# A change to a kernel

A Trainium2 kernel in raw Bass. Each change is traced through the code before it is run; then its result is given, and at the end why.

## The inputs

From the reference program:

~~~python
D_MODEL = 1024
BATCH = 1
SEQ = 512
DEPTH = 2
ATT_WIDTH = D_MODEL // 2
ATT_DIM = 64
ATT_HEADS = ATT_WIDTH // ATT_DIM
ATT_KV_HEADS = 2
KV_WIDTH = ATT_KV_HEADS * ATT_DIM
ROPE_DIM = ATT_DIM // 4
ROPE_THETA = 500000.0
CMP_BLOCK = 32
CMP_STRIDE = 16
SEL_BLOCK = 64
SEL_TOPK = 16
WINDOW = 512
Q_BLOCK = 128
FORCE_BONUS = 1.0e4
M_WIDTH = D_MODEL - ATT_WIDTH
M_HEADS = 4
M_DIM = M_WIDTH // M_HEADS
M_CHUNK = 64
M_CONV = 4
D_FF = ((8 * D_MODEL // 3 + 127) // 128) * 128
FFN_CONV = 3
RMS_EPS = 1e-6
IN_SIZES = (ATT_WIDTH, KV_WIDTH, KV_WIDTH, KV_WIDTH, KV_WIDTH, KV_WIDTH, KV_WIDTH,
            3 * ATT_HEADS, 2 * M_WIDTH, M_WIDTH, 2 * M_HEADS, M_WIDTH)
IN_COLS = sum(IN_SIZES)
kernel_name = 'hybrid_nsa_mlstm_convffn_adaln'
_drawn_inputs = setup_inputs
def setup_inputs(seed: int = 0) -> dict:
    key = jax.random.key(seed)
    ks = jax.random.split(key, 24)
    n = jax.random.normal
    L_ = DEPTH
    x = n(ks[0], (BATCH, SEQ, D_MODEL), jnp.float32)
    c = n(ks[1], (BATCH, D_MODEL), jnp.float32)
    offset = jax.random.randint(ks[2], (BATCH, 1), 0, 4096, dtype=jnp.int32)
    positions = offset + jnp.arange(SEQ, dtype=jnp.int32)[None, :]
    f_bias = jnp.linspace(3.0, 6.0, M_HEADS, dtype=jnp.float32)[None, :] + 0.1 * n(ks[3], (L_, M_HEADS))
    i_bias = 0.1 * n(ks[4], (L_, M_HEADS))
    return {
        'x': x,
        'c': c,
        'positions': positions,
        'norm1_g': 1.0 + 0.05 * n(ks[5], (L_, D_MODEL)),
        'norm2_g': 1.0 + 0.05 * n(ks[6], (L_, D_MODEL)),
        'ada_w': n(ks[7], (L_, D_MODEL, 6 * D_MODEL)) * (0.5 * D_MODEL ** -0.5),
        'ada_b': 0.02 * n(ks[8], (L_, 6 * D_MODEL)),
        'w_in': n(ks[9], (L_, D_MODEL, IN_COLS)) * D_MODEL ** -0.5,
        'cmp_pos': 0.1 * n(ks[10], (L_, 2, CMP_BLOCK, ATT_DIM)),
        'cmp_w1': n(ks[11], (L_, 2, CMP_BLOCK * ATT_DIM, ATT_DIM)) * (CMP_BLOCK * ATT_DIM) ** -0.5,
        'cmp_w2': n(ks[12], (L_, 2, ATT_DIM, ATT_DIM)) * ATT_DIM ** -0.5,
        'att_norm_g': 1.0 + 0.05 * n(ks[13], (L_, ATT_WIDTH)),
        'm_conv_w': n(ks[14], (L_, M_CONV, 2 * M_WIDTH)) * M_CONV ** -0.5,
        'm_conv_b': 0.02 * n(ks[15], (L_, 2 * M_WIDTH)),
        'm_gate_b': jnp.concatenate([i_bias, f_bias], axis=-1),
        'm_norm_g': 1.0 + 0.05 * n(ks[16], (L_, M_WIDTH)),
        'w_out': n(ks[17], (L_, D_MODEL, D_MODEL)) * D_MODEL ** -0.5,
        'ffn_up': n(ks[18], (L_, D_MODEL, 2 * D_FF)) * D_MODEL ** -0.5,
        'ffn_conv_w': n(ks[19], (L_, FFN_CONV, D_FF)) * FFN_CONV ** -0.5,
        'ffn_conv_b': 0.02 * n(ks[20], (L_, D_FF)),
        'ffn_down': n(ks[21], (L_, D_FF, D_MODEL)) * D_FF ** -0.5,
        'final_g': 1.0 + 0.05 * n(ks[22], (D_MODEL,)),
    }
def setup_inputs(seed=0):
    import zlib
    import numpy as np
    out = dict(_drawn_inputs(seed))
    spreads = {}
    factors = {'norm2_g': 2.8, 'att_norm_g': 3.295, 'm_conv_b': 8.0, 'm_norm_g': 3.756, 'ffn_conv_b': 8.0}
    for name, (base, spread) in spreads.items():
        noise = np.random.default_rng([zlib.crc32(name.encode()), seed]).standard_normal(out[name].shape)
        drawn = base * np.exp(spread * noise) if base else spread * noise
        out[name] = __import__('jax').numpy.asarray(drawn.astype(out[name].dtype))
    for name, factor in factors.items():
        out[name] = (out[name] * factor).astype(out[name].dtype)
    return out
~~~

## The kernel

This version passes the check below. Parts that the changes do not touch are left out, as marked.

~~~python
from contextlib import ExitStack
import numpy as np
import concourse.bass as bass
from concourse import mybir
dt = mybir.dt
F32, F32R, BF16 = dt.float32, dt.float32r, dt.bfloat16
ALU = mybir.AluOpType
ACT = mybir.ActivationFunctionType
AX = mybir.AxisListType
P = 128
D = 1024
T = 512
L = 2
KD = D // P
TT = T // P
F = 2816
KF = F // P
NH, DH, NG = 8, 64, 2
R = NH // NG
MH, MD = 4, 128
MC, FC = 4, 3
HALF = 8
CB, CS = 32, 16
# ... lines 24 to 31 left out
PARS = [("ada_b", 48), ("norm1_g", KD), ("norm2_g", KD), ("m_conv_w", 4 * KD), ("cmp_pos", CB),
        ("ffn_conv_b", KF), ("m_conv_b", KD), ("ffn_conv_w", 3 * KF), ("att_norm_g", KD // 2),
        ("m_norm_g", KD // 2)]
AB, N1, N2, MW, CP, FB, MB, FW, MG = (sum(n for _, n in PARS[:i]) for i in range(9))
NPAR = sum(n for _, n in PARS)
U_QKV, U_MV, U_MO, U_MQK, U_OUT, U_UP, U_DOWN, UNITS = 0, 6, 8, 10, 14, 18, 40, 52
SLOT = 2048
RAW, HI = 3, 2
AUNITS = 24
ARING = 4
# ... lines 42 to 44 left out
LOW = 32
PB = 6
# ... lines 47 to 56 stand in the diff
AOUT = 20
# ... lines 58 to 62 left out
    before = [v for v in range(u) if slot_of(v) == slot_of(u)]
    return before[-1] + 1 if before else max(v for v in range(UNITS) if slot_of(v) == slot_of(u)) - UNITS + 1
def build(nc, x, c, positions, norm1_g, norm2_g, ada_w, ada_b, w_in, cmp_pos, cmp_w1, cmp_w2,
# ... lines 66 to 68 left out
    with ctx:
        cursor = [16512]
        def place(name, shape, dtype=F32, at=None):
            size = int(np.prod(shape[1:])) * (2 if dtype == BF16 else 4)
            if at is None:
                at = cursor[0]
                cursor[0] += (size + 31) // 32 * 32
            return nc.alloc_sbuf_tensor_at(name, shape, dtype, offset=at)
# ... lines 77 to 83 stand in the diff
        w_raw = place("w_raw", [P, RAW, SLOT])
# ... lines 85 to 91 left out
        craw = [sq[:], hm[:, 2, :], late_craw[:, 0, :], late_craw[:, 1, :]]
        ident = place("ident", [P, P])
        pick = place("pick", [P, MH], F32R)
        identb = place("identb", [P, P], BF16)
        tri = place("tri", [P, P], BF16)
        triT = place("triT", [P, P], BF16)
        ones = place("ones", [P, P])
# ... lines 99 to 103 left out
        par = place("par", [P, NPAR])
        cact = place("cact", [P, KD])
        mod = place("mod", [P, 48])
        am = place("am", [P, 2, KD])
# ... lines 108 to 113 stand in the diff
        union = cursor[0]
# ... lines 115 to 120 left out
            def place(self, name, shape, dtype=F32):
                size = (int(np.prod(shape[1:])) * 4 + 31) // 32 * 32
                t = place(name, shape, dtype, at=self.at)
                self.at += size
                assert self.at <= self.stop, (name, self.at - self.stop)
                return t
# ... lines 127 to 129 left out
        qk = place("qk", [P, NJ, T], F32R, at=tok_at)
        mw = place("mw", [P, 3, T], at=tok_at)
        mws = place("mws", [P, 2, W_ALL], at=tok_at + 3 * T * 4)
        v_sw = mix.place("v_sw", [P, TT, 2, NG, DH + 1])
        v_m = mix.place("v_m", [P, TT, MH, MD + 1])
        mixt_at = mix.at
        mixt = mix.place("mixt", [P, TT, D])
# ... lines 137 to 139 left out
        mqk = mix.place("mqk", [P, 2 * MH, T])
        xab = place("xab", [P, 4, 2, CS // 2 * NCP], at=mqk_at)
        w1 = place("w1", [P, 2, CB // 2, DH], at=mqk_at + 8192)
        arow = mix.place("arow", [P, T], F32R)
        late = mix.at
        pt = mix.place("pt", [P, 2, 2, T])
# ... lines 146 to 162 left out
        over = place("over", [P, TT, HALF], at=late + 4096 + 64 + 320)
# ... lines 164 to 171 stand in the diff
        hidv = att.place("hidv", [DH, NG, 4, NCP])
        kcmp = att.place("kcmp", [P, NG, NCP])
        vcmp = att.place("vcmp", [P, NG, R, DH])
# ... lines 175 to 182 stand in the diff
        ssq2 = att.place("ssq2", [P, TT, NH + MH])
        sqj = att.place("sqj", [P, MD])
# ... lines 185 to 187 left out
        psum = ctx.enter_context(nc.psum_tensor("psum", [P, 8, T], F32))
        bank = [psum[:, i, :] for i in range(8)]
        def sem(name):
            return ctx.enter_context(nc.semaphore(name))
# ... lines 192 to 199 left out
        s_const, s_ang, s_sin = sem("s_const"), sem("s_ang"), sem("s_sin")
# ... lines 201 to 211 left out
        s_cv1, s_cv2, s_cv3 = sem("s_cv1"), sem("s_cv2"), sem("s_cv3")
        s_craw = sem("s_craw")
        s_rope = sem("s_rope")
        s_ift, s_ib, s_ln, s_rows, s_col, s_acol = (sem(n) for n in
                                                    ("s_ift", "s_ib", "s_ln", "s_rows", "s_col", "s_acol"))
        s_tp, s_thi, s_tev = sem("s_tp"), sem("s_thi"), sem("s_tev")
        s_hid, s_hids, s_cmp, s_cmpev = sem("s_hid"), sem("s_hids"), sem("s_cmp"), sem("s_cmpev")
        s_cS, s_csub, s_cexp, s_cT, s_cTev, s_cO, s_cev = (sem(n) for n in (
            "s_cS", "s_csub", "s_cexp", "s_cT", "s_cTev", "s_cO", "s_cev"))
# ... lines 221 to 228 stand in the diff
        s_rt2, s_mixa, s_mixm = sem("s_rt2"), sem("s_mixa"), sem("s_mixm")
        s_mT, s_mhi, s_mlo = sem("s_mT"), sem("s_mhi"), sem("s_mlo")
        s_xu = sem("s_xu")
        s_y1, s_y2, s_z, s_fv, s_fhi, s_flo = (sem(n) for n in (
            "s_y1", "s_y2", "s_z", "s_fv", "s_fhi", "s_flo"))
        s_fin, s_yT, s_yev = sem("s_fin"), sem("s_yT"), sem("s_yev")
# ... lines 235 to 250 stand in the diff
            if t < TT - 1:
# ... lines 252 to 279 left out
        def _(sp):
# ... lines 281 to 310 left out
            def load_ada(j):
                sp.wait_ge(s_aused, EARLY)
                sp.dma_start(a_slot[j % ARING].rearrange("p (k n) -> p k n", k=KD // 2), ada_rows(0, j))\
                    .then_inc(s_a[j % ARING], 16)
# ... lines 315 to 323 stand in the diff
                    sp.wait_ge(s_aused, j - 5 + 1)
                sp.dma_start(a_out[i % 5].rearrange("p (k n) -> p k n", k=KD // 2), ada_rows(0, j))\
                    .then_inc(s_e[i], 16)
            def load_next(n):
                l, j = divmod(AOUT + n, AUNITS)
                for i in range(2):
                    if n == 0:
                        sp.wait_ge(s_mixm, MH)
# ... lines 332 to 374 left out
                def beside(step):
                    if l == 0 and step == 0:
                        load_next(0)
                    for n in range(1, NEXT):
                        if l == 0 and NEXT_LOAD[n] == step:
                            load_next(n)
# ... lines 381 to 393 left out
        def _(pool):
# ... lines 395 to 414 left out
            def low(l, u):
                pool.wait_ge(s_hi, l * UNITS + u + 1)
                g.tensor_tensor(w_lo[:, slot_of(u), :], w_raw[:, slot_of(u), :],
                                w_hi[:, u % HI, :].bitcast(F32), ALU.subtract).then_inc(s_lo, 1)
# ... lines 419 to 447 left out
            for l in range(L):
                pool.wait_ge(s_ss, 2 * l + 1)
                low_by_quarters(l, 1)
# ... lines 451 to 478 stand in the diff
# ... lines 479 to 504 left out
        def _(act):
# ... lines 506 to 532 left out
            def high(l, u, n=SLOT):
                r = slot_of(u)
                before = sum(slot_of(v) == r for v in range(u))
                per = sum(slot_of(v) == r for v in range(UNITS))
                act.wait_ge(s_w[r], l * (32 * per) + 32 * (before + 1))
                act.wait_ge(s_used, l * UNITS + u - 1 + CREDIT)
                s.activation(w_hi[:, u % HI, 0:n], w_raw[:, r, 0:n], ACT.Copy).then_inc(s_hi, 1)
# ... lines 540 to 566 left out
            for l in range(L):
# ... lines 568 to 584 left out
                for u in range(U_OUT):
# ... lines 586 to 592 left out
                    if u == U_MV + 1:
                        for t in range(TT):
# ... lines 595 to 605 stand in the diff
                        for t in range(TT):
                            projected(act, l, 0, t)
                            s.activation(tok[:, 0:NH, t, :].rearrange("p h (s d) -> p h s d", s=2),
                                         bank[t].rearrange("p (h s d) -> p h s d", h=NH, s=1)
                                         .broadcast_to([P, NH, 2, DH]), ACT.Copy).then_inc(s_qev, 1)
# ... lines 611 to 618 stand in the diff
                                s.activation(craw[c8 - MH], bank[c8 % 4], ACT.Copy).then_inc(s_craw, 1)
                    if u == U_MQK:
# ... lines 621 to 627 left out
                    if u == U_MQK + 1:
# ... lines 629 to 633 left out
                        s.activation(fe[:], fe[:], ACT.Ln, bias=ones[0:MH, 0:1]).then_inc(s_ln, 1)
                        for t in range(TT):
# ... lines 636 to 671 stand in the diff
                                 scale=par[:, MG + c8:MG + c8 + 1]).then_inc(s_mhi, 1)
                for h in range(MH + 1):
                    if h < MH:
                        for j in range(TT):
# ... lines 676 to 680 left out
# ... lines 681 to 687 stand in the diff
# ... lines 688 to 730 left out
        def _(dve):
# ... lines 732 to 762 left out
# ... lines 763 to 768 stand in the diff
                                axis=AX.X, op=ALU.add).then_inc(s_ms, 1)
# ... lines 770 to 772 left out
                v.tensor_tensor(diag[:], ident[:].unsqueeze(1).broadcast_to([P, TT, P]),
                                ms[:].unsqueeze(2).broadcast_to([P, TT, P]), ALU.mult).then_inc(s_dg, 1)
# ... lines 775 to 878 left out
            for l in range(L):
# ... lines 880 to 948 left out
                for n in range(4):
# ... lines 950 to 979 stand in the diff
                for r in range(R):
# ... lines 981 to 993 left out
                for t in range(TT):
# ... lines 995 to 1016 stand in the diff
# ... lines 1017 to 1021 left out
                gates = gat[:].rearrange("p t (h b) -> p t h b", b=3)
# ... lines 1023 to 1028 left out
                for t in range(TT):
                    dve.wait_ge(s_cO, l * TT + t + 1)
                    v.tensor_tensor(mixt[:, t, 0:T].rearrange("p (h d) -> p h d", h=NH),
# ... lines 1032 to 1069 stand in the diff
                                           scalar=par[:, MG + c8:MG + c8 + 1], in1=h_hi[:, c8, :].bitcast(F32),
                                           op0=ALU.mult, op1=ALU.subtract).then_inc(s_mlo, 1)
                def head_out(h):
                    for e in range(2):
                        dve.wait_ge(s_mO, l * 8 + 2 * h + e + 1)
                        ps = bank[6 + e][:, 0:2 * (MD + 1)].rearrange("p (t d) -> p t d", t=2)
# ... lines 1076 to 1089 left out
                for h in range(MH):
                    for j in range(TT):
# ... lines 1092 to 1094 left out
                            dve.wait_ge(s_mO, l * 8 + 2 * (h - 1))
# ... lines 1096 to 1106 stand in the diff
                        dve.wait_ge(s_rt2, l * 2 + 1)
                        v.reciprocal(ssq2[:, :, 0:NH], ssq2[:, :, 0:NH])
                        dve.drain()
                        for t in range(TT):
                            o3 = mixt[:, t, 0:T].rearrange("p (h d) -> p h d", h=NH)
# ... lines 1112 to 1169 left out
        def _(pe):
# ... lines 1171 to 1298 left out
            for l in range(L):
# ... lines 1300 to 1365 left out
                def compressed_outputs(t):
                    pe.wait_ge(s_cTev, l * 2 + (2 if t >= 2 else t // 2 + 1))
                    for g in range(NG):
                        last = m(bank[C_BANK[t]][:, g * R * DH:(g + 1) * R * DH], pT[:, t, g, :],
                                 vcmp[:, g].rearrange("p r d -> p (r d)"), start=True, stop=True)
# ... lines 1371 to 1409 stand in the diff
                    for n in ((0,), (), (1, 2), (3, 4))[kk]:
# ... lines 1411 to 1414 left out
                def beside_mqk(i, kk):
# ... lines 1416 to 1431 left out
                    else:
# ... lines 1433 to 1442 stand in the diff
                token_unit(l, U_MO + 1, 512, beside_mo2)
                for i in range(4):
# ... lines 1445 to 1448 left out
                    else:
# ... lines 1450 to 1524 stand in the diff
                    if z >= 3:
                        pe.wait_ge(s_mWS, l * 16 + z - 2)
                    ps, bc = pair(z % 3)
                    m(ps[:, 0:n], mqk[:, MH + h, j * P:(j + 1) * P], mqk[:, h, j * P:T], start=True, stop=True)
                    m(bc[:, 0:n], pick[:, h:h + 1].broadcast_to([P, P]), arow[:, j * P:T], start=True, stop=False)
                    m(bc[:, 0:P], identb[:], triT[:], start=False, stop=True).then_inc(s_mS, 1)
# ... lines 1531 to 1543 left out
# ... lines 1544 to 1552 stand in the diff
# ... lines 1553 to 1651 left out
~~~

## The check

Each version is built for the chip and then run in the instruction-level simulator with its race detector on. The run must end, and the outputs must be finite and agree with the reference within bounds. A version can fail by a data race, a semaphore race, a deadlock, NaN or inf, wrong values, a read of memory that it has not written, or a refusal by the build. The simulator fills memory that was never written with NaN and refuses most reads of bytes that still belong to an earlier tile.

## Change 1, to the kernel above

~~~diff
--- before.py
+++ after.py
@@ -47,10 +47,17 @@
 NJ = 16
 J_K, J_X = 8, 12
 T_BANK = (4, 5, 7, 6)
-NW = NH * TT
-BH = 2
-NB = NH // BH
-BW = BH * TT
+BLOCKS = [(t, g) for t in range(TT) for g in range(NG)]
+NBLK = len(BLOCKS)
+STEPS = [(b, kb) for b, (t, g) in enumerate(BLOCKS) for kb in range(t + 1)]
+NZ = len(STEPS)
+FIRST = [STEPS.index((b, 0)) for b in range(NBLK)]
+LAST = [STEPS.index((b, t)) for b, (t, g) in enumerate(BLOCKS)]
+MAXES = [(b, h) for b in range(NBLK) for h in range(R)]
+WHOLE = 16
+NE = WHOLE + 2 * (len(MAXES) - WHOLE)
+MAX_A = {0: 16, 1: 17, 2: 18, 3: 19, 4: 20, 5: 22, 6: 23, 7: 24, 8: 26, 9: 27, 10: 28, 11: 29, 12: 30, 13: 31}
+MAX_B = {4: 21, 7: 25}
 W_OFF = [0, 512, 896, 1152]
 W_ALL = 1280
 AIN = 12
@@ -77,7 +84,8 @@
         xT = place("xT", [P, KD, T])
         qm = place("qm", [P, NH, T], F32R, at=cursor[0])
         h_hi = place("h_hi", [P, KD, T], F32R)
-        ot = place("ot", [DH + 1, 2, T], at=cursor[0])
+        t12 = place("t12", [P, 2, 2, R, DH], at=cursor[0])
+        sqb = place("sqb", [P, R, DH], at=cursor[0] + 4 * 4 * T)
         late_craw = place("late_craw", [P, 2, T], at=cursor[0] + 2 * 4 * T)
         h_lo = place("h_lo", [P, KD, T], F32R)
         raw_at = cursor[0]
@@ -108,6 +116,8 @@
         cos = place("cos", [P, TT, 2, HALF])
         sin = place("sin", [P, TT, 2, HALF])
         cmask = place("cmask", [P, TT, NCP])
+        branch = place("branch", [P, 2])
+        own = place("own", [P, R])
         gate_b = place("gate_b", [MH, L, 2])
         ada_at = cursor[0]
         a_raw = place("a_raw", [P, 2, SLOT])
@@ -164,8 +174,6 @@
         att = Region(ada_at, union)
         ib, fb, fe, brow = (att.place(n, [MH, T]) for n in ("ib", "fb", "fe", "brow"))
         mrow = fe
-        t12 = place("t12", [P, 2, 2, TT, DH], at=ada_at)
-        sqb = place("sqb", [P, TT, DH], at=ada_at + 4096)
         gat = att.place("gat", [P, TT, NGATE])
         csc = place("csc", [P, TT, NH, NCP], at=hm_at)
         hidk = att.place("hidk", [DH, NG, NCP])
@@ -175,8 +183,8 @@
         w2 = att.place("w2", [DH, 2, DH])
         cmx = att.place("cmx", [P, TT, NH])
         csum = att.place("csum", [P, TT, NH])
-        nmx = att.place("nmx", [P, NB, TT, BH, 2])
-        coef = att.place("coef", [P, 2, TT])
+        nmx = att.place("nmx", [P, NBLK, 2 * R])
+        coef = att.place("coef", [P, 2, R])
         acol = att.place("acol", [P, 2, TT, MH])
         den = att.place("den", [P, 2, 2])
         ssq = att.place("ssq", [P, TT, NH + MH])
@@ -221,8 +229,7 @@
         s_gat = sem("s_gat")
         s_S, s_nm, s_ST, s_exp, s_PV = (sem(n) for n in ("s_S", "s_nm", "s_ST", "s_exp", "s_PV"))
         s_nr, s_nrow = sem("s_nr"), sem("s_nrow")
-        s_qm0, s_qm = sem("s_qm0"), sem("s_qm")
-        s_oev, s_oT = sem("s_oev"), sem("s_oT")
+        s_qm = sem("s_qm")
         s_gated, s_comb, s_asq = sem("s_gated"), sem("s_comb"), sem("s_asq")
         s_mS, s_mW, s_mWS = sem("s_mS"), sem("s_mW"), sem("s_mWS")
         s_mO, s_mev = sem("s_mO"), sem("s_mev")
@@ -235,16 +242,13 @@
         block = ctx.enter_context(nc.Block())
         def pair(i):
             return bank[2 * i], bank[2 * i + 1]
-        CONV_AT = {3: MH, 5: MH + 2}
+        CONV_AT = {2: (MH, 2), 4: (MH, 1), 6: (MH, 0), 7: (MH + 2, 2), 9: (MH + 2, 1), 10: (MH + 2, 0)}
         C_BANK = (6, 7, 4, 5)
-        def score_bank(w):
-            return 4 if w < BW and w % 2 else 6
-        BESIDE, AHEAD = (0, 2, 3, 5, 7, 8, 8, 8, 8), (1, 0, 1, 1, 1, 0, 0, 0)
-        def beside(z):
-            b, i = z // BW + 1, z % BW
-            return range(b * BW + BESIDE[i], b * BW + BESIDE[i + 1]) if b < NB else range(0)
-        def done_beside(z):
-            return BW + sum(len(beside(i)) for i in range(z + 1))
+        def max_events(m):
+            return (m,) if m < WHOLE else (2 * m - WHOLE, 2 * m - WHOLE + 1)
+        def block_q(tile, b):
+            t, gr = BLOCKS[b]
+            return tile[:, gr * R:(gr + 1) * R, t * P:(t + 1) * P]
         def unit_used(eng, l, u):
             eng.wait_ge(s_used, l * UNITS + (u + 1 + CREDIT))
         def projected(eng, l, group, t):
@@ -315,9 +319,9 @@
             def load_out(j):
                 i = j - AIN
                 if i < 2:
-                    sp.wait_ge(s_ST, NW)
+                    sp.wait_ge(s_ST, NZ)
                 elif i == 2:
-                    sp.wait_ge(s_asq, NH)
+                    sp.wait_ge(s_asq, NBLK)
                 elif i < 5:
                     sp.wait_ge(s_mS, MH * TT)
                 else:
@@ -451,28 +455,27 @@
                 g.memset(v_sw[:, :, :, :, DH:DH + 1], 1.0)
                 g.memset(v_m[:, :, :, MD:MD + 1], 1.0)
                 pool.drain().then_inc(s_vone, 1)
-                for u in range(2, 16):
-                    if u == U_OUT + 1:
-                        unit_used(pool, l, U_OUT - 1)
-                        for h in range(BH, NH):
-                            q = qk[:, h, :].bitcast(F32)
-                            g.tensor_tensor(qm[:, h, :], q, ones[:, 0:1].broadcast_to([P, T]), ALU.mult)\
-                                .then_inc(s_qm, 1)
+                for u in range(2, 15):
                     if u in (4, 5):
                         low_part(l, u, 4 * 288)
                     else:
                         low(l, u)
-                for h in range(NH):
-                    pool.wait_ge(s_gated, l * NH + h + 1)
-                    o3 = mixt[:, :, h * DH:(h + 1) * DH]
+                unit_used(pool, l, U_OUT - 1)
+                for b in range(2, NBLK):
+                    g.tensor_tensor(block_q(qm, b), block_q(qk, b).bitcast(F32),
+                                    ones[:, 0:1].unsqueeze(2).broadcast_to([P, R, P]), ALU.mult).then_inc(s_qm, 1)
+                for b, (t, gr) in enumerate(BLOCKS):
+                    pool.wait_ge(s_gated, l * NBLK + b + 1)
+                    o3 = mixt[:, t, gr * R * DH:(gr + 1) * R * DH].rearrange("p (h d) -> p h d", h=R)
                     for br in range(2):
-                        g.tensor_tensor(o3, o3, t12[:, h % 2, br], ALU.add)
+                        g.tensor_tensor(o3, o3, t12[:, b % 2, br], ALU.add)
                         if br == 0:
                             pool.drain()
                     pool.drain()
-                    if h >= 1:
-                        pool.wait_ge(s_asq, l * NH + h)
+                    if b >= 1:
+                        pool.wait_ge(s_asq, l * NBLK + b)
                     g.tensor_tensor(sqb[:], o3, o3, ALU.mult).then_inc(s_comb, 1)
+                low(l, 15)
                 for q in range(4):
                     for c8 in (2 * q, 2 * q + 1):
                         if c8 < KD - 2:
@@ -595,11 +598,6 @@
                             projected(act, l, 3, t)
                             s.activation(v_m[:, t, :, 0:MD], bank[t].rearrange("p (h d) -> p h d", h=MH), ACT.Copy)\
                                 .then_inc(s_mvev, 1)
-                    if u == U_MQK + 3:
-                        act.wait_ge(s_col, l + 1)
-                        cols = bank[6][:, 0:2 * TT * MH].rearrange("p (i t h) -> p i t h", i=2, t=TT)
-                        s.activation(acol[:, 0], cols[:, 0], ACT.Copy)
-                        s.activation(acol[:, 1], cols[:, 1], ACT.Exp, scale=-1.0).then_inc(s_acol, 1)
                     if u < U_OUT - 1:
                         high(l, u + 2, n=width(u + 2))
                     if u == 1:
@@ -611,8 +609,8 @@
                     if u >= U_MQK:
                         unit_used(act, l, u)
                         if u == U_OUT - 1:
-                            s.activation(qm[:, 0:BH, :], qk[:, 0:BH, :].bitcast(F32), ACT.Copy)\
-                                .then_inc(s_qm0, 1)
+                            for b in range(2):
+                                s.activation(block_q(qm, b), block_q(qk, b).bitcast(F32), ACT.Copy)
                         for c8 in (2 * (u - U_MQK), 2 * (u - U_MQK) + 1):
                             conv_first(c8)
                             if c8 >= MH:
@@ -636,36 +634,33 @@
                             act.wait_ge(s_csub, l * TT + t + 1)
                             s.activation(csc[:, t], csc[:, t], ACT.Exp).then_inc(s_cexp, 1)
                 def max_rows(b):
-                    act.wait_ge(s_nr, l * NB + b + 1)
-                    if b:
-                        act.wait_ge(s_qm, l * (NH - BH) + BH * b)
-                    else:
-                        act.wait_ge(s_qm0, l + 1)
-                    s.activation(qm[DH:DH + 2, BH * b:BH * (b + 1), :], psum[DH:DH + 2, 6:6 + BH, :], ACT.Copy)\
-                        .then_inc(s_nrow, 1)
+                    act.wait_ge(s_nr, l * NBLK + b + 1)
+                    if b >= 2:
+                        act.wait_ge(s_qm, l * (NBLK - 2) + b - 1)
+                    rows = bank[4 + b if b < 2 else 2 * (FIRST[b] % 2)][DH:DH + 2 * R, 0:P]
+                    for h in range(R):
+                        last = s.activation(block_q(qm, b)[DH:DH + 2 * R, h, :], rows, ACT.Copy,
+                                            scale=own[DH:DH + 2 * R, h:h + 1])
+                    last.then_inc(s_nrow, 1)
+                act.drain()
                 max_rows(0)
-                def evacuate(h):
-                    act.wait_ge(s_PV, l * NW + TT * h + TT)
-                    if h:
-                        act.wait_ge(s_oT, l * NH + h)
-                    s.activation(ot[:], psum[0:DH + 1, 4:6, :], ACT.Copy).then_inc(s_oev, 1)
-                for z in range(NW):
-                    if z % TT == 1 and z > TT:
-                        evacuate(z // TT - 1)
-                    if z % BW == BW - 1 and z < NW - 1:
-                        max_rows(z // BW + 1)
-                    if z == 2:
-                        high(l, U_OUT + 1)
-                    if z == 20:
+                max_rows(1)
+                for z, (b, kb) in enumerate(STEPS):
+                    if z == 13:
                         for c8 in range(2, 2 * MH):
                             conv_silu(c8)
-                    n = (TT - z % TT) * P
-                    act.wait_ge(s_ST, l * NW + z + 1)
+                    if z == 15:
+                        high(l, U_OUT + 1)
+                    act.wait_ge(s_ST, l * NZ + z + 1)
                     if z >= 2:
-                        act.wait_ge(s_PV, l * NW + z - 1)
-                    s.activation(pt[:, z % 2, :, 0:n], psum[:, 2 * (z % 2):2 * (z % 2) + 2, 0:n], ACT.Exp)\
-                        .then_inc(s_exp, 1)
-                evacuate(NH - 1)
+                        act.wait_ge(s_PV, l * NZ + z - 1)
+                    s.activation(pt[:, z % 2], psum[:, 2 * (z % 2):2 * (z % 2) + 2, :], ACT.Exp).then_inc(s_exp, 1)
+                    if z + 2 < NZ and STEPS[z + 2][1] == 0:
+                        max_rows(STEPS[z + 2][0])
+                act.wait_ge(s_col, l + 1)
+                cols = bank[6][:, 0:2 * TT * MH].rearrange("p (i t h) -> p i t h", i=2, t=TT)
+                s.activation(acol[:, 0], cols[:, 0], ACT.Copy)
+                s.activation(acol[:, 1], cols[:, 1], ACT.Exp, scale=-1.0).then_inc(s_acol, 1)
                 def mixer_high(c8):
                     act.wait_ge(s_mT, l * KD + c8 + 1)
                     s.activation(h_hi[:, c8, :], bank[c8 % 4], ACT.Copy,
@@ -681,7 +676,7 @@
                             s.activation(mw[:, z % 3, 0:n], pair(z % 3)[1][:, 0:n], ACT.Exp,
                                          bias=acol[:, 0, j, h:h + 1]).then_inc(s_mW, 1)
                     if h == 1:
-                        act.wait_ge(s_asq, l * NH + NH)
+                        act.wait_ge(s_asq, l * NBLK + NBLK)
                         s.activation(ssq2[:, :, 0:NH], ssq[:, :, 0:NH], ACT.Sqrt, bias=eps[:, 0:1],
                                      scale=1.0 / DH).then_inc(s_rt2, 1)
                     if h == MH:
@@ -763,6 +758,11 @@
             for i in range(4):
                 last = v.tensor_copy(par_all[:, i, 0:tile_rows[i]], bank[7][:, i * P:i * P + tile_rows[i]])
             last.then_inc(s_pall, 1)
+            dve.wait_ge(s_const, 1)
+            v.tensor_reduce(out=branch[:], in_=ident[:, DH:DH + 2 * R].rearrange("p (h b) -> p b h", b=2),
+                            axis=AX.X, op=ALU.add)
+            v.tensor_reduce(out=own[:], in_=ident[:, DH:DH + 2 * R].rearrange("p (h b) -> p h b", b=2),
+                            axis=AX.X, op=ALU.add)
             def rstd(n):
                 dve.wait_ge(s_ss, n + 1)
                 v.tensor_reduce(out=ms[:], in_=bank[7][:, 0:3 * TT].rearrange("p (s t) -> p t s", t=TT),
@@ -950,30 +950,32 @@
                     dve.wait_ge(s_thi, l * (NJ - 4) + n + 1)
                     v.tensor_tensor(qk[0:DH, J_X + n, :], bank[T_BANK[n]][0:DH, :], qk[0:DH, J_K + n, :].bitcast(F32),
                                     ALU.subtract)
-                    row = DH + n // NG
-                    v.tensor_copy(qk[DH:P, J_X + n, :], ident[DH:P, row:row + 1].broadcast_to([DH, T]))\
+                    br = n // NG
+                    v.tensor_copy(qk[DH:P, J_X + n, :], branch[DH:P, br:br + 1].broadcast_to([DH, T]))\
                         .then_inc(s_tev, 1)
                 for h in range(NH):
                     dve.wait_ge(s_thi, l * (NJ - 4) + 4 + h + 1)
                     low = qk[DH:P, h, :]
                     v.scalar_tensor_tensor(out=low, in0=bank[T_BANK[h % 4]][DH:P, :], scalar=DH ** -0.5,
                                            in1=low.bitcast(F32), op0=ALU.mult, op1=ALU.subtract).then_inc(s_tev, 1)
+                def conv_tap(c0, k):
+                    sh = MC - 1 - k
+                    for c8 in (c0, c0 + 1):
+                        if k == 2 and c0 >= MH:
+                            dve.wait_ge(s_craw, l * MH + c8 - MH + 1)
+                        elif k == 2:
+                            dve.wait_ge(s_cv1, l * 2 * MH + c8 + 1)
+                        last = v.scalar_tensor_tensor(
+                            out=mqk[:, c8, sh:T], in0=(bank[c8 % 4] if c0 < MH else craw[c8 - MH])[:, 0:T - sh],
+                            scalar=par[:, MW + k * KD + c8:MW + k * KD + c8 + 1], in1=mqk[:, c8, sh:T],
+                            op0=ALU.mult, op1=ALU.add)
+                        if k == 0:
+                            last.then_inc(s_cv2, 1)
+                    if k:
+                        dve.drain()
                 def conv_rest(c0):
                     for k in (2, 1, 0):
-                        sh = MC - 1 - k
-                        for c8 in (c0, c0 + 1):
-                            if k == 2 and c0 >= MH:
-                                dve.wait_ge(s_craw, l * MH + c8 - MH + 1)
-                            elif k == 2:
-                                dve.wait_ge(s_cv1, l * 2 * MH + c8 + 1)
-                            last = v.scalar_tensor_tensor(
-                                out=mqk[:, c8, sh:T], in0=(bank[c8 % 4] if c0 < MH else craw[c8 - MH])[:, 0:T - sh],
-                                scalar=par[:, MW + k * KD + c8:MW + k * KD + c8 + 1], in1=mqk[:, c8, sh:T],
-                                op0=ALU.mult, op1=ALU.add)
-                            if k == 0:
-                                last.then_inc(s_cv2, 1)
-                        if k:
-                            dve.drain()
+                        conv_tap(c0, k)
                 conv_rest(0)
                 dve.wait_ge(s_cmp, l + 1)
                 v.tensor_copy(kcmp[:].rearrange("p g n -> p (g n)"), bank[5][:, 0:NG * NCP])
@@ -995,22 +997,6 @@
                     v.tensor_tensor(csc[:, t], csc[:, t], cmx[:, t, :].unsqueeze(2).broadcast_to([P, NH, NCP]),
                                     ALU.subtract).then_inc(s_csub, 1)
                 conv_rest(2)
-                dve.wait_ge(s_ln, l + 1)
-                one = ones[0:MH, 0:1].broadcast_to([MH, T])
-                v.scalar_tensor_tensor(out=fb[:], in0=fb[:], scalar=0.0, in1=fe[:], op0=ALU.min, op1=ALU.subtract)
-                dve.drain()
-                v.tensor_tensor_scan(brow[:], one, fb[:], 0.0, ALU.mult, ALU.add)
-                dve.drain()
-                v.tensor_tensor(ib[:], ib[:], brow[:], ALU.subtract)
-                dve.drain()
-                v.tensor_tensor_scan(fb[:], one, ib[:], -3.0e38, ALU.mult, ALU.max)
-                dve.drain()
-                v.tensor_tensor(mrow[:], brow[:], fb[:], ALU.add)
-                v.tensor_scalar(arow[0:MH, :], fb[:], -1.0, None, ALU.mult)
-                dve.drain()
-                v.scalar_tensor_tensor(out=arow[LOW:LOW + MH, :], in0=fb[:], scalar=-1.0,
-                                       in1=arow[0:MH, :].bitcast(F32), op0=ALU.mult, op1=ALU.subtract)
-                dve.drain().then_inc(s_rows, 1)
                 dve.wait_ge(s_cexp, l * TT + TT)
                 v.tensor_reduce(out=csum[:], in_=csc[:], axis=AX.X, op=ALU.add)
                 dve.drain()
@@ -1032,38 +1018,69 @@
                                     bank[C_BANK[t]].rearrange("p (h d) -> p h d", h=NH),
                                     csum[:, t, :].unsqueeze(2).broadcast_to([P, NH, DH]), ALU.mult)\
                         .then_inc(s_cev, 1)
-                def maxima(w):
-                    h, t = w // TT, w % TT
-                    b, n = score_bank(w), (t + 1) * P
-                    dve.wait_ge(s_S, l * NW + w + 1)
-                    v.tensor_reduce(out=nmx[:, h // BH, t, h % BH, :], in_=psum[:, b:b + 2, 0:n],
-                                    axis=AX.X, op=ALU.max, negate=True).then_inc(s_nm, 1)
-                for w in range(BW):
-                    maxima(w)
-                def gated(h):
-                    dve.wait_ge(s_oT, l * NH + h + 1)
-                    ps = psum[:, 6:8, 0:TT * (DH + 1)].rearrange("p b (t d) -> p b t d", t=TT)
+                def gate_scan():
+                    dve.wait_ge(s_ln, l + 1)
+                    one = ones[0:MH, 0:1].broadcast_to([MH, T])
+                    v.scalar_tensor_tensor(out=fb[:], in0=fb[:], scalar=0.0, in1=fe[:], op0=ALU.min, op1=ALU.subtract)
+                    dve.drain()
+                    v.tensor_tensor_scan(brow[:], one, fb[:], 0.0, ALU.mult, ALU.add)
+                    dve.drain()
+                    v.tensor_tensor(ib[:], ib[:], brow[:], ALU.subtract)
+                    dve.drain()
+                    v.tensor_tensor_scan(fb[:], one, ib[:], -3.0e38, ALU.mult, ALU.max)
+                    dve.drain()
+                    v.tensor_tensor(mrow[:], brow[:], fb[:], ALU.add)
+                    v.tensor_scalar(arow[0:MH, :], fb[:], -1.0, None, ALU.mult)
+                    dve.drain()
+                    v.scalar_tensor_tensor(out=arow[LOW:LOW + MH, :], in0=fb[:], scalar=-1.0,
+                                           in1=arow[0:MH, :].bitcast(F32), op0=ALU.mult, op1=ALU.subtract)
+                    dve.drain().then_inc(s_rows, 1)
+                def maxima(m):
+                    b, h = MAXES[m]
+                    t, gr = BLOCKS[b]
+                    n = (t + 1) * P
+                    for i, e in enumerate(max_events(m)):
+                        dve.wait_ge(s_S, l * NE + e + 1)
+                        if m < WHOLE:
+                            out, src = nmx[:, b, 2 * h:2 * h + 2], bank[6 + e % 2][:, 0:2 * n]\
+                                .rearrange("p (b n) -> p b n", b=2)
+                        else:
+                            out, src = nmx[:, b, 2 * h + i:2 * h + i + 1], bank[6 + e % 2][:, 0:n]
+                        v.tensor_reduce(out=out, in_=src, axis=AX.X, op=ALU.max, negate=True).then_inc(s_nm, 1)
+                for m in range(WHOLE):
+                    maxima(m)
+                def gated(b):
+                    t, gr = BLOCKS[b]
+                    dve.wait_ge(s_PV, l * NZ + LAST[b] + 1)
+                    ps = psum[:, 4:6, 0:R * (DH + 1)].rearrange("p b (h d) -> p b h d", h=R)
                     v.reciprocal(coef[:], ps[:, :, :, DH])
                     dve.drain()
-                    v.tensor_tensor(coef[:], coef[:], gates[:, :, h, 1:3].rearrange("p t b -> p b t"), ALU.mult)
+                    v.tensor_tensor(coef[:], coef[:],
+                                    gates[:, t, gr * R:(gr + 1) * R, 1:3].rearrange("p h b -> p b h"), ALU.mult)
                     dve.drain()
-                    if h >= 2:
-                        dve.wait_ge(s_comb, l * NH + h - 1)
-                    v.tensor_tensor(t12[:, h % 2], ps[:, :, :, 0:DH],
-                                    coef[:].unsqueeze(3).broadcast_to([P, 2, TT, DH]), ALU.mult)\
+                    if b >= 2:
+                        dve.wait_ge(s_comb, l * NBLK + b - 1)
+                    v.tensor_tensor(t12[:, b % 2], ps[:, :, :, 0:DH],
+                                    coef[:].unsqueeze(3).broadcast_to([P, 2, R, DH]), ALU.mult)\
                         .then_inc(s_gated, 1)
-                def squares(h):
-                    dve.wait_ge(s_comb, l * NH + h + 1)
-                    v.tensor_reduce(out=ssq[:, :, h], in_=sqb[:], axis=AX.X, op=ALU.add).then_inc(s_asq, 1)
-                for z in range(NW):
-                    for w in beside(z):
-                        maxima(w)
+                def squares(b):
+                    t, gr = BLOCKS[b]
+                    dve.wait_ge(s_comb, l * NBLK + b + 1)
+                    v.tensor_reduce(out=ssq[:, t, gr * R:(gr + 1) * R], in_=sqb[:], axis=AX.X, op=ALU.add)\
+                        .then_inc(s_asq, 1)
+                for z, (b, kb) in enumerate(STEPS):
+                    if z in MAX_A:
+                        maxima(MAX_A[z])
+                    if z == LAST[b]:
+                        gated(b)
+                    if z in MAX_B:
+                        maxima(MAX_B[z])
                     if z in CONV_AT:
-                        conv_rest(CONV_AT[z])
-                    if z % TT == 0 and z:
-                        gated(z // TT - 1)
-                        if z > TT:
-                            squares(z // TT - 2)
+                        conv_tap(*CONV_AT[z])
+                    if z == 14:
+                        gate_scan()
+                    if z == LAST[b] and b >= 1:
+                        squares(b - 1)
                 def mixer_low(c8):
                     dve.wait_ge(s_mhi, l * KD + c8 + 1)
                     v.scalar_tensor_tensor(out=h_lo[:, c8, :], in0=bank[c8 % 4],
@@ -1096,11 +1113,8 @@
                         v.scalar_tensor_tensor(out=mws[:, h % 2, W_OFF[j]:W_OFF[j] + n],
                                                in0=pair(z % 3)[0][:, 0:n], scalar=MSCALE, in1=mw[:, z % 3, 0:n],
                                                op0=ALU.mult, op1=ALU.mult).then_inc(s_mWS, 1)
-                        if z == 1:
-                            gated(NH - 1)
                         if z == 3:
-                            squares(NH - 2)
-                            squares(NH - 1)
+                            squares(NBLK - 1)
                         if j == 1 and h >= 1:
                             head_out(h - 1)
                     if h == 1:
@@ -1371,39 +1385,35 @@
                     last.then_inc(s_cO, 1)
                 def gate_columns():
                     pe.wait_ge(s_rows, l + 1)
-                    pe.wait_ge(s_cev, l * TT + 1)
+                    pe.wait_ge(s_nm, l * NE + NE)
                     for i, rows in enumerate((ib, mrow)):
                         for t in range(TT):
                             last = m(bank[6][:, i * 16 + t * MH:i * 16 + (t + 1) * MH],
                                      rows[:, t * P:(t + 1) * P], ident[0:MH, 0:MH], start=True, stop=True)
                     last.then_inc(s_col, 1)
-                def scores(w, after_head=None):
-                    h, t = w // TT, w % TT
-                    b, n = score_bank(w), (t + 1) * P
-                    if w == 0:
-                        pe.wait_ge(s_cev, l * TT + TT)
-                        pe.wait_ge(s_acol, l + 1)
-                    elif after_head is not None:
-                        pe.wait_ge(s_gated, l * NH + after_head + 1)
-                    elif w >= BW:
-                        if w == BW:
-                            pe.wait_ge(s_nrow, l * NB + 1)
-                        pe.wait_ge(s_nm, l * NW + w)
-                    elif w >= 2:
-                        pe.wait_ge(s_nm, l * NW + w - 1)
-                    for br in range(2):
-                        ps = bank[b + br]
-                        m(ps[:, 0:n], qk[:, h, t * P:(t + 1) * P], qk[:, J_K + 2 * br + h // R, 0:n],
-                          start=True, stop=False)
-                        last = m(ps[:, t * P:n], identb[:], tri[:], start=False, stop=True)
-                    last.then_inc(s_S, 1)
+                def maxima(n):
+                    b, h = MAXES[n]
+                    t, gr = BLOCKS[b]
+                    keys, q = (t + 1) * P, qk[:, gr * R + h, t * P:(t + 1) * P]
+                    for i, e in enumerate(max_events(n)):
+                        if e < 2:
+                            pe.wait_ge(s_cev, l * TT + TT)
+                        else:
+                            pe.wait_ge(s_nm, l * NE + e - 1)
+                        if n < WHOLE:
+                            ps = bank[6 + e % 2][:, 0:2 * keys].rearrange("p (b n) -> p b n", b=2)
+                            m(ps, q, qk[:, J_K + gr:J_K + gr + 3:2, 0:keys], start=True, stop=False)
+                            last = m(ps[:, :, t * P:keys], identb[:], tri[:].unsqueeze(1).broadcast_to([P, 2, P]),
+                                     start=False, stop=True)
+                        else:
+                            ps = bank[6 + e % 2]
+                            m(ps[:, 0:keys], q, qk[:, J_K + 2 * i + gr, 0:keys], start=True, stop=False)
+                            last = m(ps[:, t * P:keys], identb[:], tri[:], start=False, stop=True)
+                        last.then_inc(s_S, 1)
                 def max_rows(b):
-                    pe.wait_ge(s_nm, l * NW + (b + 1) * BW)
-                    for h in range(BH):
-                        for t in range(TT):
-                            last = m(bank[6 + h][DH:DH + 2, t * P:(t + 1) * P], nmx[:, b, t, h, :], ident[:],
-                                     start=True, stop=True)
-                    last.then_inc(s_nr, 1)
+                    pe.wait_ge(s_nm, l * NE + max_events(R * b + R - 1)[-1] + 1)
+                    m(bank[4 + b if b < 2 else 2 * (FIRST[b] % 2)][DH:DH + 2 * R, 0:P], nmx[:, b, :], ident[:],
+                      start=True, stop=True).then_inc(s_nr, 1)
                 def beside_mo1(kk):
                     if kk == 0:
                         gate_rows()
@@ -1433,10 +1443,8 @@
                         if kk in (1, 2):
                             compressed_outputs(2 * (kk - 1))
                             compressed_outputs(2 * (kk - 1) + 1)
-                        if kk == 3:
-                            gate_columns()
-                        for w in ((), (), (), (), (0,), (1,), (2, 3), (4, 5))[kk]:
-                            scores(w)
+                        for n in range(3 * kk - 9, 3 * kk - 6) if kk >= 3 else ():
+                            maxima(n)
                 token_unit(l, U_MV, 512, beside_ada(U_MV))
                 token_unit(l, U_MV + 1, 512, beside_ada(U_MV + 1))
                 token_unit(l, U_MO, 512, beside_mo1)
@@ -1450,75 +1458,56 @@
                         pe.wait_ge(s_cv2, l * 2 * MH + 2 * i - 2)
                     column_unit(u, (bank[2 * i % 4], bank[(2 * i + 1) % 4]), KD, h_of, True, True,
                                 between=lambda kk: beside_mqk(i, kk))
-                for w in range(6, BW):
-                    scores(w)
+                maxima(WHOLE - 1)
                 max_rows(0)
+                max_rows(1)
                 def key_scores(z):
-                    h, kb = z // TT, z % TT
-                    n, g = (TT - kb) * P, h // R
+                    b, kb = STEPS[z]
+                    t, gr = BLOCKS[b]
                     keys = slice(kb * P, (kb + 1) * P)
                     if z == 0:
+                        pe.wait_ge(s_craw, l * MH + 2)
+                    if z == 1:
                         pe.wait_ge(s_craw, l * MH + MH)
-                    if z % BW == 0:
-                        pe.wait_ge(s_nrow, l * NB + z // BW + 1)
-                    if z == 0:
-                        pe.wait_ge(s_qm0, l + 1)
-                    elif kb == 0 and h >= BH:
-                        pe.wait_ge(s_qm, l * (NH - BH) + h - BH + 1)
+                    if kb == 0:
+                        pe.wait_ge(s_nrow, l * NBLK + b + 1)
                     if z >= 2:
-                        pe.wait_ge(s_exp, l * NW + z - 1)
+                        pe.wait_ge(s_exp, l * NZ + z - 1)
                     for br in range(2):
-                        ps = bank[2 * (z % 2) + br]
-                        q = qk[:, h, kb * P:T]
-                        m(ps[:, 0:n], qk[:, J_K + 2 * br + g, keys], q, start=True, stop=False)
-                        m(ps[:, 0:n], qk[:, J_X + 2 * br + g, keys], qm[:, h, kb * P:T],
-                          start=False, stop=False)
-                        last = m(ps[:, 0:P], identb[:], triT[:], start=False, stop=True)
+                        ps = bank[2 * (z % 2) + br].rearrange("p (h q) -> p h q", h=R)
+                        m(ps, qk[:, J_K + 2 * br + gr, keys], block_q(qk, b), start=True, stop=False)
+                        last = m(ps, qk[:, J_X + 2 * br + gr, keys], block_q(qm, b), start=False, stop=kb < t)
+                        if kb == t:
+                            last = m(ps, identb[:], triT[:].unsqueeze(1).broadcast_to([P, R, P]),
+                                     start=False, stop=True)
                     last.then_inc(s_ST, 1)
                 def values(z):
-                    h, kb = z // TT, z % TT
-                    pe.wait_ge(s_exp, l * NW + z + 1)
-                    if kb == 0:
-                        if h == 0:
-                            pe.wait_ge(s_nm, l * NW + BW)
-                        else:
-                            pe.wait_ge(s_oev, l * NH + h)
+                    b, kb = STEPS[z]
+                    t, gr = BLOCKS[b]
+                    if kb == 0 and b:
+                        pe.wait_ge(s_gated, l * NBLK + b)
                     for br in range(2):
-                        last = m(bank[4 + br][0:DH + 1, kb * P:T], v_sw[:, kb, br, h // R, :],
-                                 pt[:, z % 2, br, 0:(TT - kb) * P], start=(kb == 0), stop=(kb == TT - 1),
-                                 skip_group_check=True)
+                        for h in range(R):
+                            last = m(bank[4 + br][:, h * (DH + 1):(h + 1) * (DH + 1)],
+                                     pt[:, z % 2, br, h * P:(h + 1) * P], v_sw[:, kb, br, gr, :],
+                                     start=(kb == 0), stop=(kb == t), skip_group_check=True)
                     last.then_inc(s_PV, 1)
-                def outputs(h):
-                    pe.wait_ge(s_oev, l * NH + h + 1)
-                    z = TT * (h + 1)
-                    if z < NW and len(beside(z)):
-                        pe.wait_ge(s_nm, l * NW + done_beside(z))
-                    elif z == NW - BW:
-                        pe.wait_ge(s_nrow, l * NB + NB)
-                    else:
-                        pe.wait_ge(s_gated, l * NH + h)
-                    for br in range(2):
-                        for t in range(TT):
-                            last = nc.tensor.transpose(bank[6 + br][:, t * (DH + 1):(t + 1) * (DH + 1)],
-                                                       ot[:, br, t * P:(t + 1) * P], ident[0:DH + 1, 0:DH + 1])
-                    last.then_inc(s_oT, 1)
                 pe.wait_ge(s_vone, l + 1)
                 key_scores(0)
                 key_scores(1)
-                for z in range(NW):
-                    ahead = AHEAD[z % BW]
-                    for w in beside(z)[:ahead]:
-                        scores(w)
-                    if z + 2 < NW:
+                for z in range(NZ):
+                    if z in MAX_A:
+                        maxima(MAX_A[z])
+                    pe.wait_ge(s_exp, l * NZ + z + 1)
+                    if z + 2 < NZ and STEPS[z + 2][1] == 0:
+                        max_rows(STEPS[z + 2][0])
+                    values(z)
+                    if z in MAX_B:
+                        maxima(MAX_B[z])
+                    if z + 2 < NZ:
                         key_scores(z + 2)
-                    for w in beside(z)[ahead:]:
-                        scores(w, z // TT - 1 if z > TT and z % TT == 1 else None)
-                    if z // BW + 1 < NB and z % BW == TT + 1:
-                        pe.wait_ge(s_gated, l * NH + z // TT)
-                        max_rows(z // BW + 1)
-                    values(z)
-                    if z % TT == 0 and z:
-                        outputs(z // TT - 1)
+                    if z == NZ - 2:
+                        gate_columns()
                 def sources(z):
                     h, j = z // TT, z % TT
                     n = (TT - j) * P
@@ -1544,9 +1533,8 @@
                 pe.wait_ge(s_cv3, l * 2 * MH + 2 * MH)
                 for z in range(MH * TT):
                     if z == 2:
-                        outputs(NH - 1)
-                    if z == TT + 1:
-                        pe.wait_ge(s_gated, l * NH + NH)
+                        pe.wait_ge(s_gated, l * NBLK + NBLK)
+                        pe.wait_ge(s_acol, l + 1)
                     sources(z)
                     if z % TT == 1 and z > TT:
                         head_values(z // TT - 1)
~~~

### Trace

1. The hunks in order.
   - Constants: `BLOCKS`, `STEPS`, `MAXES`, `MAX_A` and `MAX_B` replace the per-head walk.
   - Placements: `t12` and `sqb` move onto `h_lo`, and `ot` goes. `branch` and `own` are new. `nmx` and `coef` are reshaped.
   - Semaphores: `s_qm0`, `s_oev` and `s_oT` go.
   - SP: the `load_out` thresholds change.
   - Pool: `qm` by blocks, combining by blocks, and `low(l, 15)` later.
   - ACT: `acol` moves behind the exponentials, `max_rows` scales by `own`, `evacuate` goes.
   - DVE: `branch`/`own` reduces, `conv_tap`, a late `gate_scan`, new `maxima`, `gated` and `squares`.
   - PE: new `maxima` in banks 6 and 7, `max_rows`, `key_scores`, and `values` with four heads in one bank. `outputs` goes and `gate_columns` moves.

2. Tables. Block b has t+1 steps, so the counts are 1,1,2,2,3,3,4,4 and NZ = 20. FIRST = 0,1,2,4,6,9,12,16 and LAST = 0,1,3,5,8,11,15,19. There are 32 maxima and NE = 16 + 32 = 48. `MAX_A` and `MAX_B` together name 16 to 31 once each. The last, m=31, gives events 46 and 47, which agrees with NE.

3. Are the maxima ready for `max_rows(b)`? It is called at FIRST[b]-2: z = 0,2,4,7,10,14 for b = 2 to 7. Block 4 needs m=19 (issued at z=3), block 5 needs 23 (z=6), block 6 needs 27 (z=9) and block 7 needs 31 (z=13). Each comes earlier.

4. Banks of the maxima. Event e uses bank 6+e%2 and waits `s_nm >= e-1`, so event e-2 has been read. The first two wait for `s_cev` TT, after which banks 4 to 7 are free of compressed outputs. A whole event spans at most 2*256 = 512 columns, one bank. `max_rows(0)` and `(1)` use banks 4 and 5, and `values(0)` follows `key_scores(0)` and `(1)`, which wait on `s_nrow`. Later rows use bank 2*(FIRST%2), free after the printed wait for `s_exp` z+1. No collision appears.

5. Do the selector rows mean what they should? `branch[p,b]` is 1 for p = 64+2h+b, and `own[p,h]` is 1 for p = 64+2h or 65+2h. Row 2h+br of the product holds the negated maximum of that head and branch. `qm` keeps it only for its own head, and `J_X` picks it only for its branch. Rows 72 to 127 of `J_X` are zero. The mathematics holds.

6. Who writes `qm` before its read? ACT copies blocks 0 and 1 and drains before overwriting rows 64 to 71. Pool writes blocks 2 to 7, and ACT waits `s_qm` b-1 (1 for b=2, 6 for b=7). PE receives both through `s_nrow`. This closes.

7. Memory. `h_lo` is 16384 bytes. `t12` takes 0 to 4096, `late_craw` 4096 to 8192, `sqb` 8192 to 9216, so they are disjoint. Their writes follow PE's unit 13. The cursor grows by only 64 bytes, and `nmx` stays at 64 floats.

8. Can the queues block one another? At FIRST[b], `values` waits `s_gated >= b`, supplied by DVE at LAST[b-1] = FIRST[b]-1. `gated(b)` waits `s_comb` b-1, and Pool block b waits `s_asq` b, met by `squares(b-1)`, whose own wait is `s_comb` b. ACT's `conv_silu` at z=13 needs the tap that DVE runs at z=10. `gate_columns` at z=18 follows `gate_scan` at z=14. No cycle is visible.

9. `values` for block 2 (t=1, g=0, steps 2 and 3). Each branch loops over h with output `bank[4 + br][:, h * 65:(h + 1) * 65]`, `start=(kb == 0)`, `stop=(kb == t)`. Columns are 0:65, 65:130, 130:195 and 195:260 of one bank, on all 128 partitions. Do four groups, each opened with `start=True`, survive together?
   - At z=2, kb=0, head 0 clears the bits of the bank, writes and sets its own 65 columns. Head 1 starts and clears the whole bank's bits again, head 0's included, then sets its own. Heads 2 and 3 do the same.
   - After z=2 the data of all four heads is present, but bits are set only on columns 195:260.
   - At z=3, kb=1, `start=False`. Heads 0, 1 and 2 find clear bits and overwrite; head 3 adds.

   The Trainium skill's PSUM page states this rule: a `first_mm` clears written bits over the whole 2 KiB bank in each quadrant it writes, and an earlier open group's next matmul then replaces its partial sum without an error. `skip_group_check=True` also turns off the group check.

10. How far does it reach? Blocks 0 and 1 have one step, so nothing is lost there. In blocks 2 to 7, head 0 to 2 of each group loses its kb=0 term. At kb=2 (block 4, z=8) the bits set at kb=1 are intact and addition works. Hence the loss is exactly key block 0, for queries 128 to 511, in six of eight heads and in both branches. The denominator in column 64 of each head loses the same terms, so the quotient is a finite softmax over too few keys. For t=1 half or more of the keys vanish. `gated` reads these banks straight into `t12`, which Pool adds into the mix, in both layers, and nothing restores them.

11. ACT `acol`. The write `s.activation(acol[:, 0], ...)` now comes right before the mixer loop, whose first `mw` uses `bias=acol[:, 0, j, h:h + 1]`. PE waits `s_acol` only at z == 2, so `s_mS` for z=0 does not follow the write in the printed lines. Does another wait on ACT close this? The deciding lines 676 to 680 are left out. The Trainium skill warns, for ScalarE's accumulator output, that program order alone does not make a same-engine read safe. This stays a possible data race, not a proven one.

12. `conv_tap` keeps a drain after taps 2 and 1 and increments `s_cv2` on both tap-0 instructions, so `conv_silu`'s counts are unchanged. `load_out` thresholds 20 and 8 match the new totals. What memory those loads cover is left out.

13. Weighing. The clearing of written bits in `values` is certain on every schedule and yields finite but wrong attention outputs. The `acol` ordering is second: it would be reported earlier, but rests on unseen lines. The forecast is finite outputs outside the bounds.

Verdict before the run: it gives wrong values (chance of passing: 4 in 100).

### Result

The version failed with a data race.

~~~text
RaceCondition: Single-core race (core 0)
READ(acol_130) without proper synchronization with prior op WRITE(acol_130) which is Activation instruction #166, but this READ is only synchronized with Activation instructions through #165.
Prior Instruction I-1572 : ACT Activation wait:S[s_col]>=1 out=[dt.float32@acol_130_set:[[32, 128], [1, 16]]] in=[dt.float32@psum_set+3072:[[4096, 128], [1, 16]], 0, 1, 0] func=ActivationFunctionType.Copy 
Current Instruction I-1575 : ACT Activation wait:S[s_mS]>=1 out=[dt.float32@mw_89_set:[[1536, 128], [1, 512]]] in=[dt.float32@psum_set+512:[[4096, 128], [1, 512]], dt.float32@acol_130_set:[[32, 128], [1, 1]], 1, 0] func=ActivationFunctionType.Exp  update:S[s_mW]++1
~~~

## Trying a fix

Step 11: I-1572 is the Copy into `acol[:, 0]` (Activation #166, waiting `s_col`); I-1575 is the z = 0 `mw` Exp, synchronized only through #165. A drain after both `acol` writes completes them first. Step 9's fault needs `start` on head 0 only.

~~~diff
--- before.py
+++ after.py
@@ -662,4 +662,5 @@
                 s.activation(acol[:, 0], cols[:, 0], ACT.Copy)
                 s.activation(acol[:, 1], cols[:, 1], ACT.Exp, scale=-1.0).then_inc(s_acol, 1)
+                act.drain()
                 def mixer_high(c8):
                     act.wait_ge(s_mT, l * KD + c8 + 1)
@@ -1491,5 +1492,5 @@
                             last = m(bank[4 + br][:, h * (DH + 1):(h + 1) * (DH + 1)],
                                      pt[:, z % 2, br, h * P:(h + 1) * P], v_sw[:, kb, br, gr, :],
-                                     start=(kb == 0), stop=(kb == t), skip_group_check=True)
+                                     start=(kb == 0 and h == 0), stop=(kb == t), skip_group_check=True)
                     last.then_inc(s_PV, 1)
                 pe.wait_ge(s_vone, l + 1)
~~~

The drain finishes both `acol` writes before any `mw` reads its bias, and waits on no other engine, so it adds no cycle. In `values`, head 0 clears each bank at kb = 0; heads 1 to 3 then overwrite clear bits, and later key blocks add for all four heads. No count or space total changes. The remaining risk is a further fault in later code or in the regions behind left-out loads, such as `a_out`; a pass is likelier. Chance of passing: 80 in 100.

The patched version passed the check.

The run confirms that the race is gone and that the outputs agree; it was not run on a chip. The drain cures the race, and `start` on head 0 only keeps all four heads' sums. The drain was not run without the `values` hunk, so step 9's wrong values are reasoned, not shown. Moving PE's `s_acol` wait ahead of `sources(0)` would order them too, through the `s_mS` wait that the message shows; it was not run.

## Why change 1 failed

On ACT, queue order alone does not order a same-engine read after write; that rule comes from the message. Before the change, `pe.wait_ge(s_acol, l + 1)` in `scores` at `w == 0` stood ahead of every `s_mS`. The Trainium skill's VectorE page measures a stale ScalarE accumulator output used as `scale`. Here the producer is a plain output and one activation intervenes, so harm on a chip is unclear and was not run.

The trace in hindsight. Step 11 found the place, but called it "a possible data race, not a proven one". Step 13 then ranked it second, despite noting that it "would be reported earlier". The printed diff shows the deleted wait in `scores`, and both `acol` writes moved from `U_MQK + 3` to the end of the exponentials. The new PE wait under `if z == 2:` comes after two `sources` calls. Following `s_acol` from its increment to its printed waiter would have made the race the likelier first report, with only the left-out lines 676 to 680 on ACT and 1531 to 1543 on PE left to doubt.

Steps 9 and 10 describe a second fault, and by the clearing rule that step 9 names the reasoning holds. The race stopped the run, so its wrong values were never seen. The patched version does not have it.

To carry over. When a change moves a write closer to a reader on the same engine, or deletes another engine's wait on that write's semaphore, find a remaining drain or wait chain that reaches the first reader, not a later trip such as z = 2.
